# A change to a kernel

A Trainium2 kernel in Tile. Each change is traced through the code before it is run; then its result is given, and at the end why.

## The inputs

From the reference program:

~~~python
D_MODEL = 1024
BATCH = 1
SEQ = 1024
DEPTH = 2
HEAD_DIM = 64
A_Q_HEADS = 8
A_KV_HEADS = 2
WINDOW = 128
ROPE_DIM = HEAD_DIM // 4
ROPE_THETA = 500000.0
B_HEADS = 4
B_DK = 64
B_DV = 64
C_HEADS = 4
C_DK = 64
C_DV = 64
CONV_WIDTH = 4
CHUNK = 64
D_FF = -(-8 * D_MODEL // (3 * 256)) * 256
D_MIX = A_Q_HEADS * HEAD_DIM + B_HEADS * B_DV + C_HEADS * C_DV
C_CONV_CH = C_HEADS * (2 * C_DK + C_DV)
IN_SIZES = (A_Q_HEADS * HEAD_DIM, A_KV_HEADS * HEAD_DIM, A_KV_HEADS * HEAD_DIM,
            B_HEADS * B_DK, B_HEADS * B_DK, B_HEADS * B_DV, B_HEADS * B_DV,
            C_CONV_CH, C_HEADS * C_DV, C_HEADS, C_HEADS)
D_IN = sum(IN_SIZES)
NORM_EPS = 1e-6
kernel_name = 'hybrid_swa_hgrn2_gdn_block'
_drawn_inputs = setup_inputs
def setup_inputs(seed: int = 0) -> dict:
    key = jax.random.key(seed)
    ks = jax.random.split(key, 24)
    f32 = jnp.float32
    def nrm(k, shape, scale):
        return jax.random.normal(k, shape, f32) * scale
    x = nrm(ks[0], (BATCH, SEQ, D_MODEL), 1.0)
    c = nrm(ks[1], (BATCH, D_MODEL), 1.0)
    positions = jnp.broadcast_to(jnp.arange(SEQ, dtype=jnp.int32)[None, :], (BATCH, SEQ))
    ada_w = nrm(ks[2], (DEPTH, D_MODEL, 6 * D_MODEL), 0.5 * D_MODEL ** -0.5)
    ada_b = nrm(ks[3], (DEPTH, 6 * D_MODEL), 0.02)
    norm_mix = 1.0 + nrm(ks[4], (DEPTH, D_MODEL), 0.05)
    w_in = nrm(ks[5], (DEPTH, D_MODEL, D_IN), D_MODEL ** -0.5)
    attn_q_norm = 1.0 + nrm(ks[6], (DEPTH, HEAD_DIM), 0.05)
    attn_k_norm = 1.0 + nrm(ks[7], (DEPTH, HEAD_DIM), 0.05)
    attn_sinks = nrm(ks[8], (DEPTH, A_Q_HEADS), 1.0)
    hgrn_lb_logits = nrm(ks[9], (DEPTH, B_HEADS * B_DK), 1.0)
    hgrn_out_norm = 1.0 + nrm(ks[10], (DEPTH, B_DV), 0.05)
    gdn_conv_w = nrm(ks[11], (DEPTH, CONV_WIDTH, C_CONV_CH), CONV_WIDTH ** -0.5)
    gdn_a_log = jnp.log(jax.random.uniform(ks[12], (DEPTH, C_HEADS), f32, 1.0, 16.0))
    dt = jnp.exp(jax.random.uniform(ks[13], (DEPTH, C_HEADS), f32, math.log(1e-3), math.log(1e-1)))
    gdn_dt_bias = dt + jnp.log(-jnp.expm1(-dt))
    gdn_out_norm = 1.0 + nrm(ks[14], (DEPTH, C_DV), 0.05)
    w_out = nrm(ks[15], (DEPTH, D_MIX, D_MODEL), D_MIX ** -0.5)
    norm_ffn = 1.0 + nrm(ks[16], (DEPTH, D_MODEL), 0.05)
    w_gate = nrm(ks[17], (DEPTH, D_MODEL, D_FF), D_MODEL ** -0.5)
    w_up = nrm(ks[18], (DEPTH, D_MODEL, D_FF), D_MODEL ** -0.5)
    w_down = nrm(ks[19], (DEPTH, D_FF, D_MODEL), D_FF ** -0.5)
    return {'x': x, 'c': c, 'positions': positions, 'ada_w': ada_w, 'ada_b': ada_b,
            'norm_mix': norm_mix, 'w_in': w_in, 'attn_q_norm': attn_q_norm,
            'attn_k_norm': attn_k_norm, 'attn_sinks': attn_sinks, 'hgrn_lb_logits': hgrn_lb_logits,
            'hgrn_out_norm': hgrn_out_norm, 'gdn_conv_w': gdn_conv_w, 'gdn_a_log': gdn_a_log,
            'gdn_dt_bias': gdn_dt_bias, 'gdn_out_norm': gdn_out_norm, 'w_out': w_out,
            'norm_ffn': norm_ffn, 'w_gate': w_gate, 'w_up': w_up, 'w_down': w_down}
def setup_inputs(seed=0):
    import zlib
    import numpy as np
    out = dict(_drawn_inputs(seed))
    spreads = {}
    factors = {'norm_mix': 2.692,
     'attn_q_norm': 8.0,
     'attn_k_norm': 8.0,
     'attn_sinks': 64.0,
     'hgrn_out_norm': 6.624,
     'gdn_out_norm': 8.0,
     'norm_ffn': 2.793}
    for name, (base, spread) in spreads.items():
        noise = np.random.default_rng([zlib.crc32(name.encode()), seed]).standard_normal(out[name].shape)
        drawn = base * np.exp(spread * noise) if base else spread * noise
        out[name] = __import__('jax').numpy.asarray(drawn.astype(out[name].dtype))
    for name, factor in factors.items():
        out[name] = (out[name] * factor).astype(out[name].dtype)
    return out
~~~

## The kernel

This version passes the check below. Parts that the changes do not touch are left out, as marked.

~~~python
import math
from contextlib import ExitStack
import concourse.bass as bass
import concourse.tile as tile
from concourse import mybir
from concourse._compat import with_exitstack
from concourse.masks import make_identity
F32 = mybir.dt.float32
F32R = mybir.dt.float32r
I32 = mybir.dt.int32
U8 = mybir.dt.uint8
AF = mybir.ActivationFunctionType
ALU = mybir.AluOpType
AX = mybir.AxisListType
PSUM = bass.MemoryType.PSUM
DRAM = bass.MemoryType.DRAM
D = 1024
S = 1024
DEPTH = 2
DFF = 2816
HT = 512
NB = 4
EPS = 1e-6
INV_FREQ = [1.0, 0.1939227432012558, 0.03760603070259094, 0.007292664609849453,
            0.0014142135623842478, 0.00027424818836152554, 5.3182957344688475e-05,
            1.0313385246263351e-05]
LEVELS = [32, 16, 8, 4, 2, 1]
HALVES = [64] + LEVELS
NL = len(HALVES)
LN_FLOOR = 60
LN_FLOOR_LN = 60 * math.log(2.0)
C_AQ, C_AK, C_CB, C_KK, C_LF, C_BV, C_BG, C_CG = 0, 512, 768, 776, 1032, 1288, 1544, 1800
TMW = 2056
N_A, N_B, N_C = 54, 40, 82
W_AQ, W_AK, W_BQ, W_BF, W_BV, W_BG, W_CQ, W_CG, W_CB = 0, 512, 768, 1024, 1280, 1536, 1792, 2560, 2816
def bc(ap, shape):
    return ap.broadcast_to(tuple(shape))
class K:
    pass
def rsqrt(k, out, in_, n, scale, eps):
    V = k.nc.vector
    sm = k.small
    v = sm.tile([128, 16], F32, name="rs_v", tag="rs")[:, :n]
    y = sm.tile([128, 16], F32, name="rs_y", tag="rs")[:, :n]
    t = sm.tile([128, 16], F32, name="rs_t", tag="rs")[:, :n]
# ... lines 46 to 53 left out
def build_consts(k, positions):
    nc, tc = k.nc, k.tc
    cp = k.const
    G, V = nc.gpsimd, nc.vector
    t1 = k.mp.tile([128, 1024], F32, name="h_ld")
    t2 = k.mp.tile([128, 6, 128], F32, name="cv").rearrange("p a t -> p (a t)")
# ... lines 60 to 68 left out
    k.identr = cp.tile([128, 128], F32R, name="identr")
    V.tensor_copy(k.identr, idt)
    k.ident = k.identr.bitcast(F32)
    k.ones = cp.tile([128, 128], F32, name="ones")
    G.memset(k.ones, 1.0)
    yield
    def sel(ap, pattern, base, cm):
        G.affine_select(out=ap, in_=ap, pattern=pattern, compare_op=ALU.is_ge, fill=0.0,
                        base=base, channel_multiplier=cm)
    G.memset(mc, 1.0)
# ... lines 79 to 86 left out
    k.mc = cp.tile([128, NL + 1, 128], F32R, name="mcr")
    V.tensor_copy(k.mc, mc)
    k.tri = cp.tile([128, 128], F32, name="tri")
    V.tensor_copy(k.tri, mc[:, NL, :])
    G.memset(k.tri[0:64, 64:128], 0.0)
    k.lmask = cp.tile([128, 7, 64], U8, name="lmask")
    k.lmask0 = cp.tile([128, 64], F32, name="lmask0")
# ... lines 94 to 107 left out
    k.cst = cp.tile([128, 128], F32R, name="cst")
    k.cst2 = cp.tile([128, 128], F32R, name="cst2")
# ... lines 110 to 114 left out
    k.incl = cp.tile([128, 64], F32, name="incl")
    k.nstrict = cp.tile([128, 64], F32, name="nstrict")
# ... lines 117 to 125 left out
    k.amask = cp.tile([128, 128], U8, name="amask")
# ... lines 127 to 129 left out
    k.cm = cp.tile([128, 2], F32, name="cm")
# ... lines 131 to 133 left out
    k.ma1 = cp.tile([128, 1], F32, name="ma1")
# ... lines 135 to 141 left out
    k.delta = cp.tile([128, 4, 32], F32, name="delta")
# ... lines 143 to 153 left out
    rem = 2 * math.pi
    parts = []
    for _ in range(4):
        e2 = math.floor(math.log2(rem)) - 7
        v = math.floor(rem / 2.0 ** e2) * 2.0 ** e2
        parts.append(v)
        rem -= v
    parts.append(rem)
    for v in parts:
        V.scalar_tensor_tensor(out=ang, in0=nn, scalar=-v, in1=ang, op0=ALU.mult, op1=ALU.add)
    lim = float.fromhex("0x1.921fb4p+1")
    V.tensor_scalar(out=ang, in0=ang, scalar1=lim, scalar2=-lim, op0=ALU.min, op1=ALU.max)
    k.sin2 = cp.tile([128, 8, 2, 8], F32, name="sin2")
    k.cos2 = cp.tile([128, 8, 2, 8], F32, name="cos2")
# ... lines 168 to 173 left out
    k.kring = cp.tile([128, 4, 2, 128], F32R, name="kring")
    k.vring = cp.tile([128, 2, 128], F32, name="vring")
    k.sB = cp.tile([128, 2, 128], F32, name="sB")
    k.sC = cp.tile([128, 2, 128], F32, name="sC")
def layer_consts(k, l, w):
    nc = k.nc
    V = nc.vector
    lp = k.lconst
    c = K()
    row = lambda ap, n: bass.AP(tensor=ap.tensor, offset=ap.offset, ap=[[0, 128], [1, n]])
    c.gq = lp.tile([128, 2, 64], F32, name="gq")
    nc.sync.dma_start(out=c.gq[:, 0, :], in_=row(w["attn_q_norm"][l], 64))
    nc.sync.dma_start(out=c.gq[:, 1, :], in_=row(w["attn_k_norm"][l], 64))
    c.sink = lp.tile([128, 8], F32, name="sink")
    nc.sync.dma_start(out=c.sink, in_=row(w["attn_sinks"][l], 8))
    c.gbc = lp.tile([128, 2, 64], F32, name="gbc")
# ... lines 190 to 192 left out
    c.nega = lp.tile([128, 4], F32, name="nega")
# ... lines 194 to 196 left out
    c.dt = lp.tile([128, 4], F32, name="dt")
    nc.sync.dma_start(out=c.dt, in_=row(w["gdn_dt_bias"][l], 4))
    c.cw = lp.tile([128, 6, 4], F32, name="cw")
    nc.sync.dma_start(out=c.cw, in_=w["gdn_conv_w"][l])
    c.lb = c.k1 = None
    if l > 0:
        c.lb = lp.tile([128, 256], F32, name="lb")
        c.k1 = lp.tile([128, 256], F32, name="k1")
# ... lines 205 to 208 left out
        V.tensor_tensor(out=mx, in0=e[:, 0, :], in1=e[:, 1, :], op=ALU.max)
        V.tensor_tensor(out=e, in0=e, in1=bc(mx[:, None, :], (128, DEPTH, 256)), op=ALU.subtract)
        nc.scalar.activation(e, e, AF.Exp)
        V.tensor_tensor(out=mx, in0=e[:, 0, :], in1=e[:, 1, :], op=ALU.add)
        V.reciprocal(mx, mx)
        V.tensor_tensor(out=e, in0=e, in1=bc(mx[:, None, :], (128, DEPTH, 256)), op=ALU.mult)
        V.tensor_tensor(out=c.lb, in0=e[:, 0, :], in1=e[:, 1, :], op=ALU.add)
        V.tensor_tensor(out=c.lb, in0=c.lb, in1=e[:, 0, :], op=ALU.subtract)
        V.tensor_scalar(out=c.k1, in0=c.lb, scalar1=-1.0, scalar2=1.0, op0=ALU.mult, op1=ALU.add)
    return c
def attention(k, lc, h, src, r2):
    nc, tc = k.nc, k.tc
    V, A, G, T = nc.vector, nc.scalar, nc.gpsimd, nc.tensor
# ... lines 222 to 224 left out
    qs = mp.tile([128, 4, 2, 64], F32R, name="a_qs")
    qT = mp.tile([128, 4, 128], F32R, name="a_qT")
    ks = mp.tile([128, 2, 2, 2, 64], F32R, name="a_ks")
# ... lines 228 to 231 left out
    sq = mp.tile([128, 10, 64], F32, name="a_sq")
    def load(b):
        at = r2[:, 2560 + 768 * (b % 2):3328 + 768 * (b % 2)]
        nc.sync.dma_start(out=at, in_=tmr[b, :, 0:768])
        return at
    nxt = load(0)
    yield 3.0
    for b in range(NB):
# ... lines 240 to 248 left out
        ss = k.small.tile([128, 10], F32, name="a_ss")
        V.tensor_reduce(out=ss, in_=sq, op=ALU.add, axis=AX.X)
        rs = k.small.tile([128, 10], F32, name="a_rs")
        rsqrt(k, rs, ss, 10, 1.0 / 64, EPS)
        rq = k.small.tile([128, 8], F32, name="a_rq")
# ... lines 254 to 266 left out
        V.tensor_tensor(out=ps_, in0=xr, in1=s16, op=ALU.mult)
        V.tensor_tensor(out=qk[:, :, 0:8], in0=pc[:, :, 0:8], in1=ps_[:, :, 8:16], op=ALU.subtract)
        V.tensor_tensor(out=qk[:, :, 8:16], in0=pc[:, :, 8:16], in1=ps_[:, :, 0:8], op=ALU.add)
        yield 4.0
        A.activation(ks[:, :, 0], bc(qk[:, 8:10, None, :], (128, 2, 2, 64)), AF.Copy)
        for u in range(2):
            V.tensor_tensor(out=ks[:, :, 1, u, :], in0=qk[:, 8:10, :],
                            in1=ks[:, :, 0, u, :].bitcast(F32), op=ALU.subtract)
        def split_q(g):
            A.activation(qs[:, :, 0, :], qk[:, 4 * g:4 * g + 4, :], AF.Copy)
            V.tensor_tensor(out=qs[:, :, 1, :], in0=qk[:, 4 * g:4 * g + 4, :],
                            in1=qs[:, :, 0, :].bitcast(F32), op=ALU.subtract)
        split_q(0)
        yield 2.0
        pk = k.pb.tile([128, 4, 128], F32R, name="pk", tag="b")
# ... lines 282 to 284 left out
        den = k.small.tile([128, 8], F32, name="a_den")
        yield 0.5
        po = k.pb.tile([128, 4, 128], F32, name="po", tag="b")
        for g in range(2):
            pq = k.pb.tile([128, 4, 128], F32R, name="pq", tag="b")
# ... lines 290 to 297 left out
            for j0 in range(0, 4, 2):
                psc = k.pb.tile([128, 2, 2, 128], F32, name="psc", tag="b")
                for jj in range(2):
                    j = j0 + jj
                    for i in range(2):
# ... lines 303 to 305 left out
                        else:
                            T.matmul(psc[:, jj].rearrange("p a b -> p (a b)"), qT[:, j, :],
                                     k.kring[:, 2 * g + i].rearrange("p a b -> p (a b)"),
                                     start=(i == 0), stop=(i == 1))
                if not first:
                    A.activation(sc[:, j0:j0 + 2, :], psc[:, :, 1 - cur, :], AF.Copy)
                V.copy_predicated(sc[:, j0:j0 + 2, :], bc(k.amask[:, None, :], (128, 2, 128)), psc[:, :, cur, :])
            yield 1.5
            mx = k.small.tile([128, 4], F32, name="a_mx")
# ... lines 315 to 317 left out
            nm = k.small.tile([128, 4], F32, name="a_nm")
# ... lines 319 to 323 left out
            es_ = k.small.tile([128, 4], F32, name="a_es")
# ... lines 325 to 331 left out
            pt = k.pb.tile([128, 4, 128], F32, name="pt", tag="b")
# ... lines 333 to 335 left out
            G.affine_select(out=ptc, in_=ptc, pattern=[[0, 4], [1, 128]],
                            compare_op=ALU.is_ge, fill=0.0, base=0, channel_multiplier=-1)
            if not first:
                A.activation(ptp, pt, AF.Copy)
                G.affine_select(out=ptp, in_=ptp, pattern=[[0, 4], [-1, 128]],
# ... lines 341 to 343 left out
            T.matmul(og, k.vring[:, cur, 64 * g:64 * g + 64], ptc.rearrange("p a b -> p (a b)"),
                     start=True, stop=first)
            if not first:
                T.matmul(og, k.vring[:, 1 - cur, 64 * g:64 * g + 64],
                         ptp.rearrange("p a b -> p (a b)"), start=False, stop=True)
            if g == 0:
                yield 0.0
        ot = mp.tile([128, 4, 128], F32, name="a_ot", tag="fo")
# ... lines 352 to 354 left out
class Finish:
    def __init__(self, k, mixr, gate, t0, b, pt, junk, swapped=False):
        self.k, self.mixr, self.t0, self.b, self.pt, self.junk, self.swapped = k, mixr, t0, b, pt, junk, swapped
        self.g4 = gate.rearrange("p (h d) -> p h d", d=64)
        self.sq = k.mp.tile([128, 4, 64], F32, name="f_sq", tag="f1")
        self.ss = k.small.tile([128, 4], F32, name="f_ss")
    def part(self, po, rows=slice(0, 128)):
        nc = self.k.nc
        p4 = po.rearrange("p (h d) -> p h d", d=64)
        for j in range(4):
            nc.scalar.activation(self.junk[rows, j, :], p4[:, j, :], AF.Square, accum_out=self.ss[rows, j:j + 1])
        nc.vector.tensor_tensor(out=self.sq[rows], in0=p4, in1=self.g4[rows], op=ALU.mult)
    def rest(self):
        k = self.k
        nc = k.nc
        r = k.small.tile([128, 4], F32, name="f_r")
        rsqrt(k, r, self.ss, 4, 1.0 / 64, EPS)
        nc.vector.tensor_tensor(out=self.sq, in0=self.sq, in1=bc(r[:, :, None], (128, 4, 64)), op=ALU.mult)
        yield 6.0
        pt = self.pt()
        for p in range(2):
            nc.tensor.transpose(pt[:, p, :], self.sq[:, 2 * p:2 * p + 2, :].rearrange("p a b -> p (a b)"), k.ident)
        ot = k.mp.tile([128, 4, 128], F32, name="f_ot", tag="fo")
        if self.swapped:
# ... lines 379 to 384 left out
def hgrn(k, lc, l, h, src, r2):
    nc, tc = k.nc, k.tc
    V, A, G, T = nc.vector, nc.scalar, nc.gpsimd, nc.tensor
    tmr = src.tm.rearrange("(b p) c -> p b c", p=128)
    mixr = src.mix.rearrange("(a p) t -> p a t", p=128)
    E = r2[:, 0:2048].rearrange("p (a l t) -> p a l t", a=2, l=NL + 1)
# ... lines 391 to 397 left out
    ld = mp.tile([128, 1024], F32, name="h_ld")
    kk, lf, vv, gate = (ld[:, 256 * i:256 * i + 256] for i in range(4))
    def load(b):
        nc.sync.dma_start(out=ld[:, 0:512], in_=tmr[:, b, C_KK:C_KK + 512])
    load(0)
    yield 3.0
    for b in range(NB):
        nc.sync.dma_start(out=ld[:, 512:1024], in_=tmr[:, b, C_BV:C_BV + 512])
        nc.sync.dma_start(out=qT, in_=src.bq.rearrange("(a p) t -> p a t", p=128)[:, :, 128 * b:128 * b + 128])
        lfh = mp.tile([128, 256], F32R, name="h_lfh")
        A.activation(lfh, lf, AF.Copy)
        lfl = mp.tile([128, 256], F32R, name="h_lfl")
        V.tensor_tensor(out=lfl, in0=lf, in1=lfh.bitcast(F32), op=ALU.subtract)
        yield 1.5
        pk = k.pb.tile([128, 2, 128], F32, name="hpk", tag="b")
# ... lines 413 to 415 left out
        for p in range(2):
            for hf in range(2):
                pd = k.pb.tile([128, 512], F32, name="pd", tag="b")
# ... lines 419 to 423 left out
        pe = k.pb.tile([128, 256], F32, name="pe", tag="b")
# ... lines 425 to 438 left out
        for lv in ((0, 1, 2, 3), (4, 5, 6)):
            pl = [k.pb.tile([128, 4, 2, 64], F32, name=f"pl{r}", tag="b") for r in range(2)]
# ... lines 441 to 466 left out
        po = k.pb.tile([128, 256], F32, name="hpo", tag="b")
        pu = k.pb.tile([128, 2, 128], F32, name="hpu", tag="b")
# ... lines 469 to 488 left out
        fin = Finish(k, mixr, gate, 4, b, lambda: k.pb.tile([128, 2, 128], F32, name="hf_pt", tag="b"),
# ... lines 490 to 492 left out
def gdn(k, lc, h, src, r4):
    nc, tc = k.nc, k.tc
    V, A, G, T = nc.vector, nc.scalar, nc.gpsimd, nc.tensor
    tmr = src.tm.rearrange("(b p) c -> p b c", p=128)
    mixr = src.mix.rearrange("(a p) t -> p a t", p=128)
    TT = r4[0][:, 0:512].rearrange("p (h t) -> p h t", h=4)
    CT = r4[0][:, 512:1024].rearrange("p (h t) -> p h t", h=4)
    AD = r4[1].rearrange("p (j c) -> p j c", c=32)
# ... lines 501 to 504 left out
    L = r4[3][:, 768:1024].rearrange("p (h d) -> p h d", h=4)
    RR = k.mp.tile([128, 2, 4, 64], F32, name="g_RR")
# ... lines 507 to 511 left out
    def load(b):
        cv = mp.tile([128, 6, 128], F32, name="cv")
        nc.sync.dma_start(out=cv, in_=src.cv.rearrange("(a p) t -> p a t", p=128)[:, :, 128 * b:128 * b + 128])
        return cv
    cb = mp.tile([128, NB, 8], F32, name="cb")
    nc.sync.dma_start(out=cb, in_=tmr[:, :, C_CB:C_CB + 8])
    be = mp.tile([128, NB, 4], F32, name="be")
    bh = mp.tile([128, NB, 4], F32, name="bh")
    gg = mp.tile([128, NB, 4], F32, name="gg")
    t1 = mp.tile([128, NB, 4], F32, name="gt1")
# ... lines 522 to 532 left out
    gm = mp.tile([128, NB, 2, 4], F32, name="gm")
# ... lines 534 to 537 left out
    pg = k.pc.tile([128, 64], F32, name="pg", tag="c")
# ... lines 539 to 542 left out
    eg = mp.tile([128, 2, NB, 4], F32, name="eg")
    A.activation(eg.rearrange("p a b h -> p (a b h)"), pg[:, 0:32], AF.Exp)
    gl = mp.tile([128, NB, 2, 2], F32, name="gl")
# ... lines 546 to 548 left out
    ggh = mp.tile([128, NB, 4], F32R, name="ggh")
    V.tensor_copy(ggh, gg)
    ggl = mp.tile([128, NB, 4], F32R, name="ggl")
    V.tensor_tensor(out=ggl, in0=gg, in1=ggh.bitcast(F32), op=ALU.subtract)
    yield 1.0
    hm = lambda hh: (hh % 2) * 2 + hh // 2
    fl = lambda ap: ap.rearrange("p a b -> p (a b)")
    for b in range(NB):
        for c in range(2):
            nc.sync.dma_start(out=gate[64 - 64 * c:128 - 64 * c, :], in_=tmr[64 * c:64 * c + 64, b, C_CG:C_CG + 256])
        pa = k.pc.tile([128, 2, 4, 64], F32, name="pa", tag="c")
        pv = k.pc.tile([128, 4, 64], F32, name="pv", tag="c")
# ... lines 561 to 566 left out
        sq = mp.tile([128, 8, 64], F32, name="g_sq", tag="g2")
        ss = k.small.tile([128, 8], F32, name="g_ss")
# ... lines 569 to 571 left out
        rr = k.small.tile([128, 8], F32, name="g_rr")
# ... lines 573 to 581 left out
        kd = mp.tile([128, 4, 64], F32, name="g_kd")
        G.tensor_tensor(out=kd, in0=kn, in1=bc(eg[:, 1, b, :, None], (128, 4, 64)), op=ALU.mult)
        qd = mp.tile([128, 4, 64], F32, name="g_qd")
        V.tensor_tensor(out=qd, in0=qn, in1=bc(eg[:, 0, b, :, None], (128, 4, 64)), op=ALU.mult)
        grs = []
        for nm, gs in (("grh", ggh), ("grl", ggl)):
            gr = mp.tile([128, 4, 64], F32R, name=nm)
# ... lines 589 to 594 left out
        p1 = k.pc.tile([128, 4, 128], F32, name="g_p1", tag="c")
        p2 = k.pc.tile([128, 2, 128], F32, name="g_p2", tag="c")
# ... lines 597 to 605 left out
        pd = k.pc.tile([128, 4, 64], F32, name="g_pd", tag="c")
# ... lines 607 to 609 left out
        Li = mp.tile([128, 4, 64], F32, name="g_Li", tag="g1b")
# ... lines 611 to 613 left out
        pkk = [k.pc.tile([128, 2, 128], F32, name=f"pkk{r}", tag="c") for r in range(2)]
# ... lines 615 to 620 left out
        AT = mp.tile([128, 4, 64], F32, name="g_AT", tag="g1")
        qkT = mp.tile([128, 2, 2, 64], F32, name="g_qkT")
# ... lines 623 to 625 left out
        at_d = mp.tile([128, 4, 32], F32, name="at_d")
# ... lines 627 to 632 left out
        U = mp.tile([128, 4, 32], F32, name="g_U")
        G.tensor_copy(U, k.delta)
        for j in range(31, 0, -1):
# ... lines 636 to 644 left out
                                       in1=U[:, i, 0:j], op0=ALU.mult, op1=ALU.add)
            if j % 8 == 4:
                yield 2.0
            if j == 28:
                p3 = k.pc.tile([128, 2, 2, 64], F32, name="g_p3", tag="c")
                for j in range(2):
                    T.transpose(fl(p3[:, j]), fl(qd[:, 2 * j:2 * j + 2, :]), k.ident)
                A.activation(wq[:, :, 1:3, :], p3, AF.Copy)
        for q in range(4):
            rows = slice(32 * q, 32 * q + 32)
            V.transpose(TT[rows, :, 32 * q:32 * q + 32].rearrange("p m (i w) -> p i m w", w=8), fl(U[rows]))
        yield 2.0
        px = k.pc.tile([128, 2, 4, 64], F32, name="g_px", tag="c")
        for hh in range(4):
            T.matmul(px[:, :, hh, :], TT[:, hm(hh), :], RR[:, :, hh, :], start=True, stop=True)
        x1 = mp.tile([128, 2, 4, 64], F32, name="g_x1", tag="g2")
        A.activation(x1, px, AF.Copy)
        yield 1.0
        pz = k.pc.tile([128, 2, 4, 64], F32, name="g_pz", tag="c")
        for hh in range(4):
            T.matmul(pz[:, :, hh, :], CT[:, hm(hh), :], x1[:, :, hh, :], start=True, stop=True)
        V.tensor_tensor(out=RR, in0=RR, in1=pz, op=ALU.add)
        yield 1.0
        px2 = k.pc.tile([128, 2, 4, 64], F32, name="g_px2", tag="c")
        for hh in range(4):
            T.matmul(px2[:, :, hh, :], TT[:, hm(hh), :], RR[:, :, hh, :], start=True, stop=True)
        wu = mp.tile([128, 2, 4, 64], F32, name="g_wu", tag="g2")
        A.activation(wu, px2, AF.Copy)
        yield 1.0
        pw = k.pc.tile([128, 2, 2, 64], F32, name="g_pw", tag="c")
        for p in range(2):
            T.transpose(fl(pw[:, p]), fl(wu[:, 0, 2 * p:2 * p + 2, :]), k.ident)
        A.activation(wq[:, :, 0:4:3, :], pw, AF.Copy)
        yield 1.0
        vn = mp.tile([128, 4, 64], F32, name="g_vn", tag="g1b")
        fin = Finish(k, mixr, gate, 6, b, lambda: k.pc.tile([128, 2, 128], F32, name="gf_pt", tag="c"), wu[:, 0], True)
        for c in range(2):
            cols = slice(64 * c, 64 * c + 64)
            oth = slice(64 - 64 * c, 128 - 64 * c)
            pop = k.pc.tile([128, 512], F32, name="g_po", tag="c")
            pq = pop[:, 0:256]
            pu = pop[:, 256:384].rearrange("p (a d) -> p a d", a=2)
            for p in range(2):
                T.matmul(pq[:, 128 * p:128 * p + 128], fl(wq[:, p, 2 * c:2 * c + 2, :]), k.sC[:, p, :],
                         start=(p == 0), stop=False, skip_group_check=True)
            V.tensor_tensor(out=fl(vn[cols]), in0=fl(wu[cols, 1]), in1=pq[cols], op=ALU.subtract)
            yield 0.8
            for p in range(2):
                for r in range(2):
                    hh = 2 * p + r
                    T.matmul(pu[64 * r:64 * r + 64, p, :], kd[cols, hh, :], vn[cols, hh, :],
                             start=False, stop=True, skip_group_check=True)
            for p in range(2):
                for r in range(2):
                    hh = 2 * p + r
                    T.matmul(pq[oth, 64 * hh:64 * hh + 64], qkT[cols, r, p, :], vn[cols, hh, :],
                             start=False, stop=True, skip_group_check=True)
            for p in range(2):
                for r in range(2):
                    rows = slice(64 * r, 64 * r + 64)
                    sv = k.sC[rows, p, 64 * r:64 * r + 64]
                    V.scalar_tensor_tensor(out=sv, in0=sv, scalar=gl[rows, b, c, p:p + 1],
                                           in1=pu[rows, p, :], op0=ALU.mult, op1=ALU.add)
            fin.part(pq[oth], oth)
            yield 1.0
        yield from fin.rest()
class Dense:
    def __init__(self, k):
        self.k = k
    def load(self, spec, into=None):
        k = self.k
        nc = k.nc
        kind, shp, parts = spec
        raw = k.wp.tile([128, 1056], F32, name="wraw")
        n = shp[0] * shp[1]
        v = raw[:, 0:n].rearrange("p (a b) -> p a b", a=shp[0])
        for sub, ap in parts:
            nc.sync.dma_start(out=sub(v), in_=ap)
        if kind == "raw":
            return v
        if into:
            hi, lo = into
        else:
            hi = k.wp.tile([128, 1056], F32R, name="whi")
            lo = k.wp.tile([128, 1056], F32R, name="wlo")
        nc.scalar.activation(hi[:, 0:n], raw[:, 0:n], AF.Copy)
        nc.vector.tensor_tensor(out=lo[:, 0:n], in0=raw[:, 0:n], in1=hi[:, 0:n].bitcast(F32), op=ALU.subtract)
        vw = lambda t: t[:, 0:n].rearrange("p (a b) -> p a b", a=shp[0])
        return vw(hi), vw(lo)
    def run(self, pieces, ahead=3):
        units = [(i, u) for i, (us, fn) in enumerate(pieces) for u in us]
        got = [[] for _ in pieces]
        nxt = done = 0
        for i, (us, fn) in enumerate(pieces):
            while nxt < len(units) and nxt < done + max(ahead, len(us)):
                pi, u = units[nxt]
                got[pi].append(self.load(u))
                nxt += 1
            fn(*got[i])
            got[i] = None
            done += len(us)
def whole(ap):
    return [(lambda v: v, ap)]
def unit(ap, a, b):
    return ("w", (a, b), whole(ap))
def mm3(k, out, lh, ll, rh, rl, first, last):
    T = k.nc.tensor
    T.matmul(out, lh, rh, start=first, stop=False)
    T.matmul(out, lh, rl, start=False, stop=False)
    T.matmul(out, ll, rh, start=False, stop=last)
    k.tick(0.64 if out.shape[-1] > 300 else 0.32)
def stg(k, name):
    return k.stg.tile([128, 512], F32, name=name, tag="stg")
def slot(k, which, name, dt=F32R):
    return k.act.tile([128, 8, HT], dt, name=name, tag=which)
class Norm:
    def __init__(self, k):
        self.k = k
    def sq(self, m, x):
        k = self.k
        if m == 0:
            self.acc = k.stg.tile([128, HT], F32, name="n_acc", tag="nacc", bufs=1)
            k.nc.scalar.activation(self.acc, x, AF.Square)
        else:
            sq = stg(k, "n_sq")
            k.nc.scalar.activation(sq, x, AF.Square)
            k.nc.vector.tensor_tensor(out=self.acc, in0=self.acc, in1=sq, op=ALU.add)
    def stat(self):
        k = self.k
        ps = k.pd.tile([128, 4], F32, name="n_ps", tag="d")
        for b in range(4):
            k.nc.tensor.matmul(ps[:, b:b + 1], self.acc[:, 128 * b:128 * b + 128], k.ones[:, 0:1], start=True, stop=True)
        r = k.small.tile([128, 4], F32, name="n_r")
        rsqrt(k, r, ps, 4, 1.0 / D, EPS)
        self.rd = self.acc.rearrange("p (b t) -> p b t", b=4)
        k.nc.vector.tensor_tensor(out=self.rd, in0=bc(k.ident[:, None, :], (128, 4, 128)),
                                  in1=bc(r[:, :, None], (128, 4, 128)), op=ALU.mult)
    def apply(self, x, acol, bcol, which, done):
        k = self.k
        nc = k.nc
        pr = k.pd.tile([128, HT], F32, name="n_pr", tag="d")
        nc.tensor.matmul(pr, k.ones, self.rd.rearrange("p b t -> p (b t)"), start=True, stop=True)
        hi = slot(k, "hi" + which, "hhi")
        lo = slot(k, "lo" + which, "hlo")
        done(hi, lo)
        for i in range(8):
            xn = stg(k, "n_xn")
            nc.vector.tensor_tensor(out=xn, in0=x[i], in1=pr, op=ALU.mult)
            nc.scalar.activation(hi[:, i, :], xn, AF.Identity, bias=bcol[:, i:i + 1], scale=acol[:, i:i + 1])
            nc.gpsimd.tensor_scalar(out=xn, in0=xn, scalar1=acol[:, i:i + 1], scalar2=bcol[:, i:i + 1],
                                    op0=ALU.mult, op1=ALU.add)
            nc.vector.tensor_tensor(out=lo[:, i, :], in0=xn, in1=hi[:, i, :].bitcast(F32), op=ALU.subtract)
            if i < 7:
                yield
def p_pieces(k, l, h, lc, st):
    nc = k.nc
    V, A, G, T = nc.vector, nc.scalar, nc.gpsimd, nc.tensor
    dst = st.dst
    wf, wt, wk = k.w["w_in_f"][l], k.w["w_in_t"][l], k.w["w_in_k"][l]
    tmr = dst.tm.rearrange("(b p) c -> p b c", p=128)
    out = []
    st.conv_ev = []
    def fm_mm(u):
        hi, lo = st.h
        ps = k.pd.tile([128, HT], F32, name="p_fm", tag="d")
        for i in range(8):
            mm3(k, ps, u[0][:, i, :], u[1][:, i, :], hi[:, i, :], lo[:, i, :], i == 0, i == 7)
        return ps
    def conv(j):
        def grab(ps, xin):
            A.activation(xin[:, 3:515], ps, AF.Copy)
            if h == 0:
                G.memset(xin[:, 0:3], 0.0)
            else:
                G.tensor_copy(xin[:, 0:3], k.carry[:, j, :])
            G.tensor_copy(k.carry[:, j, :], xin[:, 512:515])
        def ev(xin):
            cw = lc().cw
            acc = stg(k, "ca")
            A.activation(acc, xin[:, 0:512], AF.Copy, scale=cw[:, j, 0:1])
            for q in range(1, 4):
                V.scalar_tensor_tensor(out=acc, in0=xin[:, q:q + 512], scalar=cw[:, j, q:q + 1], in1=acc,
                                       op0=ALU.mult, op1=ALU.add)
            th = xin[:, 0:HT]
            A.activation(th, acc, AF.Tanh, scale=0.5)
            V.scalar_tensor_tensor(out=acc, in0=th, scalar=1.0, in1=acc, op0=ALU.add, op1=ALU.mult)
            nc.sync.dma_start(out=dst.cv[128 * j:128 * j + 128, :], in_=acc)
        def fn(u):
            ps = fm_mm(u)
            xin = k.stg.tile([128, 516], F32, name="cx", tag="cx", bufs=1)
            grab(ps, xin)
            ev(xin)
        st.conv_ev.append((grab, ev))
        return fn
    def bq(j):
        def fn(u):
            ps = fm_mm(u)
            o = stg(k, "bqo")
            A.activation(o, ps, AF.Copy)
            nc.sync.dma_start(out=dst.bq[128 * j:128 * j + 128, :], in_=o)
        return fn
    def put(o, b0, per, c0, n):
        nc.sync.dma_start(out=tmr[:, b0:b0 + per, c0:c0 + n], in_=o.rearrange("p (b c) -> p b c", b=per))
    def ev_copy(c0, n):
        def fn(ps, b0, per):
            o = stg(k, "tmo")[:, 0:per * n]
            A.activation(o, ps, AF.Copy)
            put(o, b0, per, c0, n)
        return fn
    def ev_gate(c0, gi):
        def fn(ps, b0, per):
            o = stg(k, "tmg")
            A.activation(o, ps, AF.Tanh, scale=0.5)
            V.scalar_tensor_tensor(out=o, in0=o, scalar=1.0, in1=ps, op0=ALU.add, op1=ALU.mult)
            o3 = o.rearrange("p (h d) -> p h d", d=64)
            G.tensor_tensor(out=o3, in0=o3, in1=bc(lc().gbc[:, gi:gi + 1, :], (128, 8, 64)), op=ALU.mult)
            put(o, b0, per, c0, 256)
        return fn
# ... lines 863 to 882 left out
    def tm(n, ev):
        def fn(ua, ub):
            hi, lo = st.h
            per = 2 if n <= 256 else 1
            for b0 in range(0, NB, per):
                ps = k.pd.tile([128, HT], F32, name="p_tm", tag="d")
                for bi in range(per):
                    b = b0 + bi
                    for i in range(8):
                        u = (ua, ub)[i // 4]
                        mm3(k, ps[:, n * bi:n * bi + n], hi[:, i, 128 * b:128 * b + 128], lo[:, i, 128 * b:128 * b + 128],
                            u[0][:, i % 4, :], u[1][:, i % 4, :], i == 0, i == 7)
                ev(ps[:, 0:per * n], b0, per)
        return fn
    def tmu(ap, n):
        return [unit(ap[half], 4, n) for half in range(2)]
    for j in range(6):
        out.append(([unit(wf[j], 8, 128)], conv(j)))
# ... lines 901 to 911 left out
def new_x(k, m):
    return k.xp.tile([128, HT], F32, name="xt", tag="xt")
def o_pieces(k, l, h, st, lead):
    nc = k.nc
    V, T = nc.vector, nc.tensor
    wo = k.w["w_out"][l]
    out = []
    def fn_(m0, n):
        def fn(*us):
            hi, lo = st.mix
            pss = [k.pd.tile([128, HT], F32, name="o_ps", tag="d") for _ in us]
            for ks in ((6, 7), (4, 5), (0, 1, 2, 3)):
                for ps, u in zip(pss, us):
                    for i in ks:
                        mm3(k, ps, u[0][:, i, :], u[1][:, i, :], hi[:, i, :], lo[:, i, :], i == 6, i == 3)
            for m, ps in zip(range(m0, m0 + n), pss):
                if st.xslot and m == 0:
                    st.xt = slot(k, st.xslot, "xs", F32)
                x = st.xt[:, m, :] if st.xslot else new_x(k, m)
# ... lines 931 to 935 left out
    m = 0
    while m < 8:
        n = lead if m == 0 else 1
        out.append(([unit(wo[m + i], 8, 128) for i in range(n)], fn_(m, n)))
        m += n
    return out
def f_pieces(k, l, h, st, final):
    nc = k.nc
    V, A, T = nc.vector, nc.scalar, nc.tensor
    wg, wu, wd = k.w["w_gate"][l], k.w["w_up"][l], k.w["w_down"][l]
    NF = DFF // 128
# ... lines 947 to 954 left out
    def gu(f):
        def fn(ug, uu):
            hi, lo = st.hf
            pss = []
            for u in (ug, uu):
                ps = k.pd.tile([128, HT], F32, name="gu_ps", tag="d")
                for i in range(8):
                    mm3(k, ps, u[0][:, i, :], u[1][:, i, :], hi[:, i, :], lo[:, i, :], i == 0, i == 7)
                pss.append(ps)
            t = stg(k, "g_t")
# ... lines 965 to 967 left out
            gt = k.gp.tile([128, 2, HT], F32R, name="gt", tag="gt")
            A.activation(gt[:, 0, :], t, AF.Copy)
            V.tensor_tensor(out=gt[:, 1, :], in0=t, in1=gt[:, 0, :].bitcast(F32), op=ALU.subtract)
            st.g[f] = gt
        return fn
    def down(fs, m, last):
        def fn(u):
            n = len(fs)
            ps = k.pd.tile([128, HT], F32, name="dn_ps", tag="d")
            for i, f in enumerate(fs):
# ... lines 978 to 990 left out
    for gi, fs in enumerate(groups):
        for f in fs:
            out.append(([unit(wg[f], 8, 128), unit(wu[f], 8, 128)], gu(f)))
        for m in range(8):
            out.append(([unit(wd[m, :, fs[0]:fs[-1] + 1, :], len(fs), 128)],
                        down(fs, m, gi == ng - 1)))
    return out
def store_out(k, h, m, x):
    k.nc.sync.dma_start(out=k.out[h, m], in_=x)
def x_load(k, st, h, f):
    x = new_x(k, f)
    k.nc.sync.dma_start(out=x, in_=k.w["x"][h, f])
    st.x0.append(x)
    st.np.sq(f, x)
def ada_unit(k, l, j):
    return ("raw", (8, 128), [(lambda v: v.rearrange("p a c -> p (a c)"), k.w["ada_w"][l, j])])
def first_pieces(k, st, np_, bcg, lcs):
    nc, T, V, A = k.nc, k.nc.tensor, k.nc.vector, k.nc.scalar
    mod, adab = k.mod[0], k.adab[0]
    who = "VVVGVGVVVGVVVGVV"
# ... lines 1011 to 1016 left out
    def aload():
        i = len(raws) // 2
        for q in (1, 0):
            raw = k.gp.tile([128, D], F32, name="adag", tag="gt")
            nc.sync.dma_start(out=raw, in_=k.w["ada_w"][0, 8 * q + i])
            raws.append(raw)
    def ada(i):
        if len(raws) <= 2 * i:
            aload()
        for q in (1, 0):
            ada_dot(k, raws[2 * i + 1 - q], mod[:, 8 * q + i:8 * q + i + 1], who[2 * i + 1 - q] == "G")
        m2, b2 = (t[:, 0:16].rearrange("p (q m) -> p q m", q=2)[:, :, i] for t in (mod, adab))
        V.tensor_tensor(out=m2, in0=m2, in1=b2, op=ALU.add)
        V.scalar_tensor_tensor(out=k.am[0][:, i:i + 1], in0=mod[:, 8 + i:9 + i], scalar=1.0, in1=k.gain[0][:, 0, i:i + 1],
                               op0=ALU.add, op1=ALU.mult)
# ... lines 1032 to 1039 left out
    pr = k.pc.tile([128, HT], F32, name="n_pr", tag="c")
    T.matmul(pr, k.ones, st.np.rd.rearrange("p b t -> p (b t)"), start=True, stop=True)
    hi, lo = st.h = slot(k, "hiA", "hhi"), slot(k, "loA", "hlo")
    ps, us, at = [], [], []
    for i in range(8):
# ... lines 1045 to 1048 left out
        if i < np_:
            into = None if i >= 4 else (wh[:, 1024 * i:1024 * i + 1024], wl[:, 1024 * i:1024 * i + 1024])
            us.append(dn.load(unit(wf[i], 8, 128), into))
            ps.append((k.pd if i < 3 else k.pb).tile([128, HT], F32, name="p_fm", tag="d" if i < 3 else "b"))
# ... lines 1053 to 1056 left out
        A.activation(hi[:, i, :], xn, AF.Copy)
        V.tensor_tensor(out=lo[:, i, :], in0=xn, in1=hi[:, i, :].bitcast(F32), op=ALU.subtract)
        for p, u in enumerate(us):
            for a in range(at[p], i + 1):
                mm3(k, ps[p], u[0][:, a, :], u[1][:, a, :], hi[:, a, :], lo[:, a, :], a == 0, a == 7)
            at[p] = i + 1
    xin = slot(k, "hiB", "cxs", F32).rearrange("p a t -> p (a t)")
# ... lines 1064 to 1067 left out
def ada_flush(k):
    for l, j, n in k.ada_pend:
        m = k.mod[l][:, j:j + n]
        k.nc.vector.tensor_tensor(out=m, in0=m, in1=k.adab[l][:, j:j + n], op=ALU.add)
    k.ada_pend = []
def ada_dot(k, raw, out, pool=False):
    if pool:
        k.nc.gpsimd.tensor_tensor(out=raw, in0=raw, in1=k.cond, op=ALU.mult)
        k.nc.scalar.activation(raw, raw, AF.Copy, scale=0.5, accum_out=out)
    else:
        k.nc.vector.scalar_tensor_tensor(out=raw, in0=raw, scalar=0.5, in1=k.cond, op0=ALU.mult, op1=ALU.mult,
                                         accum_out=out)
def ada_bg(k, l, j):
    def fn(raw):
        ada_dot(k, raw.rearrange("p a c -> p (a c)"), k.mod[l][:, j:j + 1])
        p = k.ada_pend
        if p and p[-1][0] == l and p[-1][1] + p[-1][2] == j:
            p[-1] = (l, p[-1][1], p[-1][2] + 1)
        else:
            p.append((l, j, 1))
    return fn
def derive(k, l, which):
    V = k.nc.vector
    if which == 0:
        V.scalar_tensor_tensor(out=k.am[l], in0=k.mod[l][:, 8:16], scalar=1.0, in1=k.gain[l][:, 0, :], op0=ALU.add, op1=ALU.mult)
    elif which == 1:
        V.scalar_tensor_tensor(out=k.af[l], in0=k.mod[l][:, 32:40], scalar=1.0, in1=k.gain[l][:, 1, :], op0=ALU.add, op1=ALU.mult)
    elif which == 2:
        V.tensor_scalar(out=k.gth[l], in0=k.mod[l][:, 40:48], scalar1=0.5, scalar2=None, op0=ALU.mult)
def split_mix(k, src, which):
    nc = k.nc
    hi = slot(k, "hi" + which, "mhi")
    lo = slot(k, "lo" + which, "mlo")
    for i in (6, 7, 4, 5, 0, 1, 2, 3):
        raw = stg(k, "mraw")
        nc.sync.dma_start(out=raw, in_=src.mix[128 * i:128 * i + 128, :])
        nc.scalar.activation(hi[:, i, :], raw, AF.Copy)
        nc.vector.tensor_tensor(out=lo[:, i, :], in0=raw, in1=hi[:, i, :].bitcast(F32), op=ALU.subtract)
    return hi, lo
class Weaver:
    def __init__(self, gens):
        self.gens = []
        for g, n in gens:
            self.add(g, n)
    def add(self, g, n):
        self.gens.append([g, 0, n, 0.0])
    def step(self, now=1e9):
        while True:
            c = [v for v in self.gens if v[3] <= now]
            if not c:
                return False
            e = min(c, key=lambda v: v[1] / v[2])
            try:
                lat = next(e[0])
            except StopIteration:
                self.gens.remove(e)
                continue
            e[1] += 1
            e[3] = (now if now < 1e8 else 0.0) + lat
            return True
class Pace:
    def __init__(self):
        self.wv, self.rate, self.credit, self.clock, self.busy = None, 0.0, 0.0, 0.0, False
    def __call__(self, dt):
        self.clock += dt
        if self.wv is None or self.busy:
            return
        self.credit = min(self.credit + dt * self.rate, 6.0)
        self.busy = True
        while self.credit >= 1.0 and self.wv.step(self.clock):
            self.credit -= 1.0
            self.clock += 0.4
        if not self.wv.gens:
            self.wv = None
        self.busy = False
def chain(*fs):
    for f in fs:
        yield from f()
@with_exitstack
def tile_hybrid(ctx, tc, names, aps, out):
    nc = tc.nc
    k = K()
    k.nc, k.tc = nc, tc
    w = k.w = dict(zip(names, aps))
    k.out = out
    tp = lambda **kw: ctx.enter_context(tc.tile_pool(**kw))
    k.const = tp(name="const", bufs=1)
    k.small = tp(name="small", bufs=4)
    k.lconst = tp(name="lconst", bufs=1)
    k.xp = tp(name="xp", bufs=10)
    k.act = tp(name="act", bufs=1)
    k.wp = tp(name="wp", bufs=3)
    k.stg = tp(name="stg", bufs=3)
    k.pd = tp(name="pd", bufs=3, space=PSUM)
    k.pb = tp(name="pb", bufs=3, space=PSUM)
    k.pc = tp(name="pc", bufs=2, space=PSUM)
    k.dram = tp(name="dram", bufs=1, space=DRAM)
    k.carry = k.const.tile([128, 6, 3], F32, name="carry")
    k.cond = k.const.tile([128, D], F32, name="cond")
    k.mod, k.adab, k.gain, k.am, k.af, k.gth = [], [], [], [], [], []
    nc.sync.dma_start(out=k.cond, in_=bass.AP(tensor=w["c"].tensor, offset=w["c"].offset, ap=[[0, 128], [1, D]]))
    for l in range(DEPTH):
        k.mod.append(k.const.tile([128, 48], F32, name=f"mod{l}"))
        k.adab.append(k.const.tile([128, 48], F32, name=f"adab{l}"))
        nc.scalar.dma_start(out=k.adab[l], in_=w["ada_b"][l])
        k.gain.append(k.const.tile([128, 2, 8], F32, name=f"gain{l}"))
        for i, n in enumerate(("norm_mix", "norm_ffn")):
            nc.scalar.dma_start(out=k.gain[l][:, i, :], in_=w[n][l])
        k.am.append(k.const.tile([128, 8], F32, name=f"am{l}"))
        k.af.append(k.const.tile([128, 8], F32, name=f"af{l}"))
        k.gth.append(k.const.tile([128, 8], F32, name=f"gth{l}"))
    k.xd = [[[w["x"][h, m] for m in range(8)] for h in range(2)]]
    k.xd += [[[k.dram.tile([128, HT], F32, name=f"xd{h}{m}") for m in range(8)] for h in range(2)]]
    k.gp = tp(name="gp", bufs=4)
    ct = k.gp.tile([128, D], F32, name="ct", tag="gt")
    nc.scalar.activation(ct, k.cond, AF.Tanh, scale=0.5)
    nc.vector.scalar_tensor_tensor(out=k.cond, in0=ct, scalar=1.0, in1=k.cond, op0=ALU.add, op1=ALU.mult)
    k.mp = tp(name="mp", bufs=1)
    k.tick = Pace()
    bcg = build_consts(k, w["positions"])
    lcs = []
    sts = {}
    for l in range(DEPTH):
        for h in range(2):
            s = sts[(l, h)] = K()
            s.g, s.x, s.x0 = {}, [], []
            s.nf, s.np = Norm(k), Norm(k)
            s.xslot = "hiA" if (l, h) == (DEPTH - 1, 1) else None
            s.nxt = None
            if l > 0:
                sts[(l - 1, h)].nxt = s
            s.dst = K()
            i = f"{l}{h}"
            s.dst.tm = k.dram.tile([HT, TMW], F32, name="tm" + i)
            s.dst.bq = k.dram.tile([256, HT], F32, name="bq" + i)
            s.dst.cv = k.dram.tile([768, HT], F32, name="cv" + i)
            s.dst.mix = k.dram.tile([1024, HT], F32, name="mix" + i)
    act = lambda fn: ([], fn)
    def xp(l, h):
        return sts[(0, h)].x0 if l == 0 else sts[(l - 1, h)].x
    def spread(gen):
        def fn():
            next(gen, None)
        return [act(fn) for _ in range(8)]
    def apply_p(l, h, which):
        def gen():
            s = sts[(l, h)]
            def done(hi, lo):
                s.h = hi, lo
            x = xp(l, h)
            m = 0
            for _ in s.np.apply(x, k.am[l], k.mod[l][:, 0:8], which, done):
                if l > 0:
                    nc.sync.dma_start(out=k.xd[l][h][m], in_=x[m])
                m += 1
                yield
            if l > 0:
                nc.sync.dma_start(out=k.xd[l][h][7], in_=x[7])
        return spread(gen())
    def apply_f(l, h, which):
        def gen():
            s = sts[(l, h)]
            def done(hi, lo):
                s.hf = hi, lo
            yield from s.nf.apply(s.x, k.af[l], k.mod[l][:, 24:32], which, done)
        return spread(gen())
    def stat_p(l, h):
        return act(lambda: sts[(l, h)].np.stat())
    def stat_f(l, h):
        return act(lambda: sts[(l, h)].nf.stat())
    def xu(f):
        return act(lambda: x_load(k, sts[(0, 1)], 1, f))
    def scr(which):
        t = slot(k, which, "scr", F32).rearrange("p a t -> p (a t)")
        return t
    def quart(t):
        return [t[:, 1024 * i:1024 * i + 1024] for i in range(4)]
    def begin_m(l, h, which):
        def fn():
            s = sts[(l, h)]
            r1, r2 = scr("hi" + which), scr("lo" + which)
            lc = lcs[l]
            s.wv = Weaver([(gdn(k, lc, h, s.dst, quart(r1)), N_C),
                           (chain(lambda: hgrn(k, lc, l, h, s.dst, r2),
                                  lambda: attention(k, lc, h, s.dst, r2)), N_A + N_B)])
        return act(fn)
    def begin_m_gdn(l, h):
        def fn():
            s = sts[(l, h)]
            r4 = [k.gp.tile([128, 2, HT], F32, name="scg", tag="gt").rearrange("p a t -> p (a t)") for _ in range(4)]
            s.wv = Weaver([(gdn(k, lcs[l], h, s.dst, r4), N_C)])
        return act(fn)
    def begin_m_rest(l, h, which):
        def fn():
            s = sts[(l, h)]
            r1, r2 = scr("hi" + which), scr("lo" + which)
            for v in s.wv.gens:
                v[1:3] = [0, v[2] - v[1]]
            s.wv.add(hgrn(k, lcs[l], l, h, s.dst, r2), N_B)
            s.wv.add(attention(k, lcs[l], h, s.dst, r1), N_A)
        return act(fn)
    def end_m(l, h):
        def fn():
            while sts[(l, h)].wv.step():
                pass
        return act(fn)
    def begin_o(l, h, which):
        def fn():
            sts[(l, h)].mix = split_mix(k, sts[(l, h)].dst, which)
        return act(fn)
    def ada(l, j):
        return ([ada_unit(k, l, j)], ada_bg(k, l, j))
    def weave(ps, extra):
        n = len(ps)
        r = []
        e = 0
        for i, p in enumerate(ps):
            r.append(p)
            while e < len(extra) and (e + 1) * n <= (i + 1) * len(extra):
                r.append(extra[e])
                e += 1
        return r
    def early(ps, acts):
        r = list(acts[:2])
        acts = acts[2:]
        for i, p in enumerate(ps):
            r.append(p)
            r += acts[:2]
            acts = acts[2:]
        return r + list(acts)
    def pace(key, steps, us):
        def fn():
            k.tick.wv, k.tick.rate = sts[key].wv, steps / us
        return act(fn)
    P = lambda l, h: p_pieces(k, l, h, lambda: lcs[l], sts[(l, h)])
    O = lambda l, h: o_pieces(k, l, h, sts[(l, h)], 3 if (l, h) == (0, 0) else 1)
    F = lambda l, h: f_pieces(k, l, h, sts[(l, h)], l == DEPTH - 1)
    der = lambda l, wh: act(lambda: (ada_flush(k), derive(k, l, wh)))
    new_lc = act(lambda: lcs.append(layer_consts(k, 1, w)))
    def rest_consts():
        for _ in bcg:
            pass
    TF, NS = 343.0, N_A + N_B + N_C
# ... lines 1311 to 1317 left out
    NP = 5
# ... lines 1319 to 1322 left out
    cvp = [0, 1, 3, 4, 5, 6]
    q = [u for i, u in enumerate(q) if i not in cvp[:NP]]
    nq = 7 - NP
    xs = [xu(i) for i in range(8)]
# ... lines 1327 to 1332 left out
    NQ = 3
# ... lines 1334 to 1359 left out
_INS = ["x", "c", "positions", "ada_w", "ada_b", "norm_mix", "w_in_f", "w_in_t", "w_in_k", "attn_q_norm", "attn_k_norm",
        "attn_sinks", "hgrn_lb_logits", "hgrn_out_norm", "gdn_conv_w", "gdn_a_log", "gdn_dt_bias", "gdn_out_norm",
        "w_out", "norm_ffn", "w_gate", "w_up", "w_down"]
def lay_in(inputs):
    import numpy as np
    a = {n: np.asarray(v) for n, v in inputs.items()}
    L = DEPTH
    def blocks(w, half=1):
        n = w.shape[-1]
        return w.reshape(L, half, D // (128 * half), 128, n).transpose(0, 1, 3, 2, 4)
    def cols(w):
        return w.reshape(L, 8, 128, -1, 128).transpose(0, 3, 2, 1, 4)
    w = a.pop("w_in")
    a["w_in_f"] = cols(np.concatenate([w[:, :, W_CQ:W_CQ + 768], w[:, :, W_BQ:W_BQ + 256]], axis=2))
    tm = (W_CG, W_BF, W_BV, W_BG, W_AQ, W_AQ + 256)
# ... lines 1375 to 1390 left out
def lay_out(o):
    import numpy as np
    return np.ascontiguousarray(o.transpose(0, 3, 1, 2).reshape(1, S, D))
def kernel(**inputs):
# ... lines 1395 to 1400 left out
    for name, a in lay_in(inputs).items():
        arrays[f"in_{name}_dram"] = a
        args.append(nc.dram_tensor(f"in_{name}_dram", a.shape, _mybir.dt.from_np(a.dtype), kind="ExternalInput").ap())
    out = nc.dram_tensor("out_0_dram", (2, 8, 128, HT), F32, kind="ExternalOutput").ap()
# ... lines 1405 to 1409 left out
~~~

## The check

Each version is built for the chip and then run in the instruction-level simulator with its race detector on. The run must end, and the outputs must be finite and agree with the reference within bounds. A version can fail by a data race, a semaphore race, a deadlock, NaN or inf, wrong values, a read of memory that it has not written, or a refusal by the build. The simulator fills memory that was never written with NaN and refuses most reads of bytes that still belong to an earlier tile. Tile gives a tile its slot at its first write; tiles of one tag take their slots in the order in which the code first writes them, while other ready work may be reordered; a deadlock over slots is found when the kernel is built.

## Change 1, to the kernel above

~~~diff
--- before.py
+++ after.py
@@ -727,8 +727,20 @@
         else:
             hi = k.wp.tile([128, 1056], F32R, name="whi")
             lo = k.wp.tile([128, 1056], F32R, name="wlo")
+        ap = parts[0][1]
+        key = ap.tensor.name, ap.offset
+        kept = k.kept.pop(key, None)
+        if kept is not None:
+            nc.sync.dma_start(out=lo[:, 0:n].bitcast(F32), in_=kept)
         nc.scalar.activation(hi[:, 0:n], raw[:, 0:n], AF.Copy)
-        nc.vector.tensor_tensor(out=lo[:, 0:n], in0=raw[:, 0:n], in1=hi[:, 0:n].bitcast(F32), op=ALU.subtract)
+        k.loads += 1
+        while k.keep and k.keep[0][0] < k.loads - 1:
+            nc.sync.dma_start(**k.keep.pop(0)[1])
+        if kept is None:
+            nc.vector.tensor_tensor(out=lo[:, 0:n], in0=raw[:, 0:n], in1=hi[:, 0:n].bitcast(F32), op=ALU.subtract)
+            k.kept[key] = k.dram.tile([128, n], F32, name=f"kept{len(k.seen)}")
+            k.seen.append(key)
+            k.keep.append((k.loads, dict(out=k.kept[key], in_=lo[:, 0:n].bitcast(F32))))
         vw = lambda t: t[:, 0:n].rearrange("p (a b) -> p a b", a=shp[0])
         return vw(hi), vw(lo)
     def run(self, pieces, ahead=3):
@@ -1184,6 +1196,7 @@
     nc.vector.scalar_tensor_tensor(out=k.cond, in0=ct, scalar=1.0, in1=k.cond, op0=ALU.add, op1=ALU.mult)
     k.mp = tp(name="mp", bufs=1)
     k.tick = Pace()
+    k.kept, k.keep, k.seen, k.loads = {}, [], [], 0
     bcg = build_consts(k, w["positions"])
     lcs = []
     sts = {}
~~~

### Trace

1. The diff, hunk by hunk.
 - Hunk 1a, in `Dense.load`: forms `key = ap.tensor.name, ap.offset` from `parts[0][1]`, pops `k.kept`, and on a hit starts a sync DMA from a DRAM tile into `lo[:, 0:n].bitcast(F32)` (tag `wlo`, pool `wp`, 3 slots).
 - Hunk 1b: raises `k.loads` and issues stores from `k.keep` that are two loads old.
 - Hunk 1c: on a miss only, keeps the Vector subtraction, makes a DRAM tile `kept{i}` of shape [128, n], and queues a store of `lo`.
 - Hunk 2: starts `k.kept, k.keep, k.seen, k.loads`. No PSUM bank or explicit semaphore changes.

2. New names. `k.kept, k.keep, k.seen, k.loads = {}, [], [], 0` runs after `k.tick = Pace()`. The next line only creates the generator `bcg`, and `k.dram` and `k.wp` were entered earlier. The printed loads are all in code called later in `tile_hybrid`, so every name exists. `kind == "raw"` returns before the new block, so ada units neither count nor get a key.

3. Key uniqueness. Do two different weights share a key?
 - `unit(wf[j], 8, 128)` indexes layer l and block j, so the offset is different for each (l, j).
 - `tmu` uses `ap[half]`, two offsets per block.
 - `wg[f]`, `wu[f]` and `wo[m]` have separate tensor names and separate offsets.
 - `wd[m, :, fs[0]:fs[-1] + 1, :]` has an offset fixed by l, m and fs[0].
 Within a (l, h) pass no two printed units coincide. The halves h=0 and h=1 load the same weights: one miss, then one hit. `pop` removes the entry, so a third load would simply miss and be computed anew.

4. Could a hit have a different n from its store? For all units with fixed sizes n is equal: 8·128 = 1024 for `wf`, `wg`, `wu` and `wo`. For `wd`, n = len(fs)·128, and the lines that form `groups` are left out. If grouping differed between halves with an equal fs[0], the shapes would disagree; nothing printed shows this, so it stays unseen.

5. Slot lifetime by hand, for misses on `wlo`, slots 0, 1, 2.
 - Load 1: `k.loads` = 1, lo in slot 0, entry (1, store of lo1).
 - Load 2: the test 1 < 2 - 1 is false; lo in slot 1, entry (2, ...).
 - Load 3: 1 < 2 is true, so the store of lo1 is issued; then lo3 is written in slot 2.
 - Load 4: 2 < 3 issues the store of lo2; lo4 takes slot 0, after the store of lo1 in code order.
 - Middle, load 100: the store of lo98 is issued; lo100 takes the slot of lo97, whose store was issued at load 99.
 - Last: loads that hit also raise the counter, so they flush what is left.
 So the store of load L is in the program one load before the slot is wanted, and Tile's release of lo depends on all its readers, that store included. This closes the stale-read and early-overwrite question for `wp`.

6. A hit writes lo before the flush. At load L+2 the kept DMA into lo comes first, taking the slot of lo(L-1), whose store was issued at load L+1 or before. The flush of lo(L) afterwards reads another slot. No store is left waiting behind the write that needs its slot.

7. Deadlock on the sync queue. A store of lo(L) waits for the Vector subtraction of load L, which comes earlier in the code and needs only raw(L), hi(L) and the slot of lo(L-3). That slot is freed by matmuls of an earlier unit and by a store that precedes it. A kept DMA needs the same slot, under the same conditions. `run` keeps up to `max(ahead, len(us))` = 3 units in flight for the printed pieces, equal to 3 slots, and `fn(*got[i])` is traced before a fourth is loaded. All dependencies point backward in the code, so no cycle arises.

8. `into` loads. In `first_pieces` units 0 to 3 use `wl[:, 1024 * i:1024 * i + 1024]`, unit 4 uses `wp`. If these are loads 1 to 5, the stores of loads 4 and 5 wait for loads 6 and 7. Is wl replaced before load 6? Its allocation and the caller's order are left out. `xin` takes tag "hiB" within the function; the printed lines do not tell whether wl has that tag. On the name pattern it would be the lo tile and not the hi tile, but this is not established. A following `run` loads three units at its start, before its first fn, which would flush both if at least two of them are not raw. No printed line shows wl's slot taken over earlier.

9. Read before write in DRAM. A hit within two loads of its miss would read a tile whose store is not yet issued. The halves are separate piece lists: `O` has 8 units, `P` at least 6 feature-major units plus halves, and `F` 44 gate and up units plus the down units. A repeat within two loads would require pairwise weaving of both halves; the final ordering is partly left out, but `weave` is printed and interleaves a list with extras such as the ada pieces. With an ordinary distance of 8 or more loads the store is in the program first.

10. Is store-then-read ordered? The Trainium skill's DMA page warns that two DMAs on one queue are unordered and need the completion semaphore. Both accesses name the same DRAM tile, for which Tile generates the wait, just as it orders `put` and the later `tmr` reads. The same tracking makes the matmuls wait for the kept DMA's write to lo.

11. Legality of operands. `lo` is F32R; both DMAs bitcast it to F32 and the DRAM tile is F32, so source and destination types match. The skill's DMA page permits casting only from GpSimd and says a float32r destination always casts; the bitcast avoids that on sync. SBUF to DRAM and back is allowed, with 128 partitions and contiguous rows of up to 4 KiB: few descriptors. One residual question is whether the builder wants an F32R matmul operand produced by an instruction with F32R output; the passing code always produces these so, but no printed line states such a refusal.

12. Values. The stored bytes are the F32R-rounded raw − hi; the second half obtains the same bytes, and hi is recomputed from the same raw. Result bits are unchanged. Distinct names `kept{len(k.seen)}` grow with `seen.append`, so no two DRAM tiles share a tag. Their total is about 2·12.6 M·4 bytes, near 100 MB, against 24 GiB of HBM.

13. Weighing. The riskiest new access is the delayed read of lo; the flush test `k.keep[0][0] < k.loads - 1` puts it one load ahead of slot reuse. The remaining risks are a builder rule on F32R producers, the unseen wl lifetime and the unseen `groups`. The forecast is a pass, with refusal by the build the likeliest way to be wrong.

Verdict before the run: it passes the check (chance of passing: 64 in 100).

### Result

The version passed the check. It also gave the right result on a Trainium2 chip.

## Why change 1 passed

A near version produced NaN or inf:

~~~text
NonfiniteError: kept243_24231 has 49152 nan elements, 100%
~~~

From that version to this one:

~~~diff
--- before.py
+++ after.py
@@ -734,11 +734,12 @@
             nc.sync.dma_start(out=lo[:, 0:n].bitcast(F32), in_=kept)
         nc.scalar.activation(hi[:, 0:n], raw[:, 0:n], AF.Copy)
-        while len(k.keep) > 1:
-            nc.sync.dma_start(**k.keep.pop(0))
+        k.loads += 1
+        while k.keep and k.keep[0][0] < k.loads - 1:
+            nc.sync.dma_start(**k.keep.pop(0)[1])
         if kept is None:
             nc.vector.tensor_tensor(out=lo[:, 0:n], in0=raw[:, 0:n], in1=hi[:, 0:n].bitcast(F32), op=ALU.subtract)
             k.kept[key] = k.dram.tile([128, n], F32, name=f"kept{len(k.seen)}")
             k.seen.append(key)
-            k.keep.append(dict(out=k.kept[key], in_=lo[:, 0:n].bitcast(F32)))
+            k.keep.append((k.loads, dict(out=k.kept[key], in_=lo[:, 0:n].bitcast(F32))))
         vw = lambda t: t[:, 0:n].rearrange("p (a b) -> p a b", a=shp[0])
         return vw(hi), vw(lo)
@@ -1196,5 +1197,5 @@
     k.mp = tp(name="mp", bufs=1)
     k.tick = Pace()
-    k.kept, k.keep, k.seen = {}, [], []
+    k.kept, k.keep, k.seen, k.loads = {}, [], [], 0
     bcg = build_consts(k, w["positions"])
     lcs = []
~~~

A kept tile must be stored before its hit reads it, and its `wlo` slot must not pass on before that store. The first point is the easiest to break at a tail, where misses stop and only hits follow.

The near version flushed with `while len(k.keep) > 1:`, and only misses append. The last miss therefore leaves its own entry behind one other; the next load stores that other, and hits never bring the length above one again, so the last miss's entry stays. Its store is not issued before its own hit, so `kept` is read from a DRAM tile never written, which the simulator holds as NaN. The message fits: `kept243` is 100% NaN, and 49152 = 128 × 384, so n = 3 × 128. That is likely a `wd` unit of a three-block group, the last miss of the program; the `groups` lines are left out.

Here `k.loads += 1` runs on every non-raw load, hit or miss, and `k.keep[0][0] < k.loads - 1` issues load L's store at load L+2. Its slot is wanted again at L+3, one load later. The second hunk's `k.loads` start at 0 serves this count. The deciding rule, that a kept tile must be stored before its hit, comes from the code; the NaN comes from the message.

The trace in hindsight. The forecast was right. Step 5 decided it: "loads that hit also raise the counter, so they flush what is left", with the store of load L at L+2 and slot reuse at L+3, both recounted. Step 9 rightly places the danger at a hit within two loads: the `kept` read stands before the flush.

No step that bears on the verdict is false. Step 11's rows "of up to 4 KiB" are slightly short: the `wp` tiles are 1056 floats wide, so a row can reach 4224 bytes, which changes nothing in its conclusion.

Steps 4, 8 and 9 rested on left-out lines (`groups`, the lifetime of `wl`, the final piece order), and the name pattern in step 8 was a guess. The pass settles these for this program, and step 11's doubt about an F32R operand written by a bitcast DMA only as far as this DMA from a DRAM tile goes.

To carry over. When a store is deferred in a queue that later loads drain, run the tail by hand: check that the drain also advances on loads that add nothing, before the first read back and before the source slot is reused.
